# A change to a kernel

A Trainium2 kernel in raw Bass. Each change is traced through the code before it is run; then its result is given, and at the end why.

## The inputs

From the reference program:

~~~python
D_MODEL = 1024
BATCH = 1
SEQ = 256
DEPTH = 1
HEAD_DIM = 64
N_Q_HEADS = 8
N_KV_HEADS = 2
WINDOW = 128
ATT_BLOCK = 128
N_BUCKETS = 32
MAX_DISTANCE = 128
REC_HEADS = 4
REC_KEY_DIM = 128
REC_VAL_DIM = 128
REC_CHUNK = 64
D_FF = 2816
PLE_DIM = 256
EPS = 1e-6
ATT_Q_W = N_Q_HEADS * HEAD_DIM
ATT_KV_W = N_KV_HEADS * HEAD_DIM
REC_K_W = REC_HEADS * REC_KEY_DIM
REC_V_W = REC_HEADS * REC_VAL_DIM
IN_W = ATT_Q_W + 2 * ATT_KV_W + 2 * REC_K_W + 2 * REC_V_W + 2 * D_MODEL
DEPTH_2 = 2
SB_HEADS = 8
SB_HEAD_DIM = 64
SB_WIDTH = SB_HEADS * SB_HEAD_DIM
RW_HEADS = 8
RW_HEAD_DIM = 64
RW_WIDTH = RW_HEADS * RW_HEAD_DIM
RW_DECAY_LORA = 64
RW_AAA_LORA = 64
RW_GATE_LORA = 160
RW_GN_EPS = 64e-5
RW_IN = 3 * RW_WIDTH + RW_DECAY_LORA + RW_AAA_LORA + RW_GATE_LORA
HYB_IN = 3 * SB_WIDTH + RW_IN
HYB_OUT = SB_WIDTH + RW_WIDTH
MLA_HEADS = 16
MLA_NOPE = 64
MLA_ROPE = 32
MLA_V = 64
MLA_Q_RANK = 384
MLA_KV_RANK = 256
MLA_DOWN = MLA_Q_RANK + MLA_KV_RANK + MLA_ROPE
def setup_inputs(seed=0):
    out = dict(first_inputs(seed))
    for name, value in second_inputs(seed + 1).items():
        if name != "x":
            out[name + "_2"] = value
    return out
def setup_inputs(seed=0):
    import zlib
    import numpy as np
    out = dict(_drawn_inputs(seed))
    spreads = {}
    factors = {'rec_norm': 3.056,
     'norm_ple': 5.269,
     'ffn_conv_b_2': 8.0,
     'ple_gate_norm_2': 5.81,
     'rw_w2_2': 3.13,
     'rw_a0_2': 4.102,
     'rw_k_k_2': 4.266,
     'rw_k_a_2': 3.017,
     'rw_ln_w_2': 3.019,
     'rw_ln_b_2': 8.0,
     'mla_q_norm_2': 8.0,
     'mla_kv_norm_2': 5.951}
    for name, (base, spread) in spreads.items():
        noise = np.random.default_rng([zlib.crc32(name.encode()), seed]).standard_normal(out[name].shape)
        drawn = base * np.exp(spread * noise) if base else spread * noise
        out[name] = __import__('jax').numpy.asarray(drawn.astype(out[name].dtype))
    for name, factor in factors.items():
        out[name] = (out[name] * factor).astype(out[name].dtype)
    return out
~~~

## The kernel

This version passes the check below. Parts that the changes do not touch are left out, as marked.

~~~python
from contextlib import ExitStack
import numpy as np
import concourse.bass as bass
from concourse import mybir
F32 = mybir.dt.float32
F32R = mybir.dt.float32r
I32 = mybir.dt.int32
U8 = mybir.dt.uint8
ALU = mybir.AluOpType
ACT = mybir.ActivationFunctionType
AX = mybir.AxisListType
P = 128
SEQ = 256
TT = SEQ // P
D = 1024
KD = D // P
F = 2816
KF = F // P
GROUPS = KF // 2
BAY = 2048
BAYS = 6
# ... lines 22 to 25 left out
class Signal:
    def __init__(self, ctx, nc, name, book, new):
        self.sem = ctx.enter_context(nc.semaphore(name))
        self.name, self.book, self.new, self.count = name, book, new, 0
    def inc(self, *event, by=1):
        self.count += by
        assert (self.name, event) not in self.new, (self.name, event)
        self.new[self.name, event] = self.count
        return self.sem, by
    def at(self, *event):
        if self.book:
            return self.sem, self.book[self.name, event]
        return self.sem, 1
    def last(self):
        return self.sem, self.count
# ... lines 41 to 43 left out
        self.count = since + per * times
    def at_group(self, i, f, g, *event):
        if not self.book:
            return self.sem, 1
        first = g if g < 4 or g == GROUPS - 1 else 2 + g % 2
        per = self.book[self.name, ("per", f)]
        value = self.book[self.name, (f, first, *event)] + (g - first) // 2 * per
        return self.sem, value if i is None else i * per + value
# ... lines 52 to 62 left out
        both = masks[:, len(LEVELS) + n]
# ... lines 64 to 117 left out
def column_blocks(w, starts, width=256):
# ... lines 119 to 155 left out
    for n, (key, _) in enumerate(MIX_COLUMNS):
        if key[0] == "ri":
            out["mix_in"][n] = evens_first(out["mix_in"][n], 256).reshape(P, -1)
    for n, (key, _) in enumerate(HYB_COLUMNS):
# ... lines 160 to 176 left out
def in_halves(t):
    return t.rearrange("p (a b) -> p b a" if len(t.shape) == 2 else "p k (a b) -> p k b a", a=2)
def two_halves(t):
    return t.rearrange("p (a b) -> p a b" if len(t.shape) == 2 else "p k (a b) -> p k a b", a=2)
def back_in_order(t):
    return t.rearrange("p (b a) -> p a b" if len(t.shape) == 2 else "p k (b a) -> p k a b", a=2)
def build(nc, I, scratch, out, book):
    new = {}
    ctx = ExitStack()
    with ctx:
        def sb(name, shape, dt=F32):
            return ctx.enter_context(nc.sbuf_tensor(name, shape, dt))
        def signal(name):
            return Signal(ctx, nc, name, book, new)
# ... lines 191 to 198 left out
        rb = sb("norm_factors", [P, SEQ])
# ... lines 200 to 203 left out
        gpad = sb("conv_input", [P, 2, 2, SEQ + 2])
# ... lines 205 to 215 left out
        def carve_split(at, name, *shape):
            end = at + int(np.prod(shape))
            assert end <= ARENA, end
            return nc.alloc_sbuf_tensor_at(name, [P, *shape], F32R, offset=arena_byte + 4 * at), end
        def carve(at, *shape):
            end = at + int(np.prod(shape))
            assert end <= ARENA, end
            view = arena[:, at:end]
            names = "abcd"[:len(shape)]
            if len(shape) > 1:
                view = view.rearrange(f"p ({' '.join(names)}) -> p {' '.join(names)}", **dict(zip(names, shape)))
            return view, end
        hidT, at = carve(0, 2, 2, SEQ)
        gatev, at = carve(at, 2, 2, SEQ)
        gluT, at = carve(at, 2, 2, SEQ)
        glu2, at = carve(at, 2, 2, SEQ)
# ... lines 232 to 239 stand in the diff
        ps = ctx.enter_context(nc.psum_tensor("ps", [P, 8, 512], F32))
        column = vector_places()
        def col(name, j=0):
            if name == "norm_ffn1":
                return first_gains[:, j:j + 1]
            return cols[:, column[name] + j:column[name] + j + 1]
        chunks, plan = {}, []
        def chunk(key, view, rows=slice(0, P)):
            chunks[key] = len(chunks)
# ... lines 249 to 254 left out
        def ffn_chunks(f):
            first = len(chunks)
            plan.append(("ffn", f, I[f"{f}_in"].rearrange("n p c -> p n c"), I[f"{f}_out"].rearrange("n p c -> p n c")))
            for n in range(3 * GROUPS):
                chunks[f, n] = first + n
        ffn_chunks("ffn1")
        rows_chunks("ple1_proj")
        for n, (key, _) in enumerate(MIX_COLUMNS):
# ... lines 263 to 298 left out
        halves_in = {kind: signal(f"first_{kind}_half_in") for kind in ("gate", "up")}
# ... lines 300 to 310 left out
        mean_ready = signal("mean_squares_ready")
        rstd_ready = signal("rstd_ready")
        sums_p = signal("squares_added")
        diag_ready = signal("diagonals_ready")
        spread_p = signal("factors_spread")
        rb_ready = signal("factors_kept")
        gained = signal("h_times_gain")
        folded = signal("squares_folded")
        emb_p = signal("embedding_projected")
        emb_a = signal("embedding_kept")
# ... lines 321 to 326 stand in the diff
        hid_ready = signal("hidden_ready")
        hid_hi_ready = signal("hidden_first_part_ready")
        hid_lo_ready = signal("hidden_second_part_ready")
        w_hi_ready = signal("weights_first_part_ready")
        w_lo_d = signal("weights_second_part_by_vector")
        x_hi_a = signal("x_first_part_by_scalar")
        x_lo_d = signal("x_second_part_by_vector")
        acc_ready = signal("projection_ready")
        stored = signal("output_stored")
        out_a = signal("output_by_scalar")
# ... lines 337 to 345 left out
        orec, _ = carve(at - 2 * RH * SEQ, TT, 512)
        osq, _ = carve(at - RH * SEQ, TT, 512)
# ... lines 348 to 359 left out
        late_hi, _ = carve_split(ARENA - 2 * BAY, "gate_weights_first_parts", 2, BAY)
        mT, _ = carve(0, KD, SEQ)
        mix_out_hi = [late_hi[:, 0], late_hi[:, 1], carve_split(17664, "mix_out_first_parts_2", BAY)[0][:],
                      carve_split(2048, "mix_out_first_parts_3", BAY)[0][:]]
# ... lines 364 to 399 left out
        pgate, _ = carve(0, KD, SEQ)
        sqg, _ = carve(4096, KD, SEQ)
        outb, _ = carve(4096, TT, D)
# ... lines 403 to 418 left out
        G, _ = carve(0, 2, 8, 4, P)
# ... lines 420 to 435 left out
        M1, _ = carve(at, 4, 4, HALF)
# ... lines 437 to 439 left out
        rs, _ = carve(at - 2048 - 2048, 8, 64)
        us, _ = carve(at - 2048 - 2048 + 512, 8, 64)
        s0, _ = carve(14080, RWT, 2, 64)
        yv, _ = carve(at - 2048 - 2048 + 1024, 2, 8, 64)
# ... lines 444 to 448 left out
        ysq, _ = carve(at - 3072, 2, 8, 64)
# ... lines 450 to 455 left out
        row_heads, _ = carve(12544, RWT, P)
        heads_in = signal("row_heads_in")
        key_rows, _ = carve(13056, SEQ)
# ... lines 459 to 480 left out
        hyb_hi, _ = carve_split(16128, "hybrid_weights_first_parts", 2, BAY)
        hyb_hi0, _ = carve_split(23296, "first_hybrid_weights_first_parts", BAY)
        esq0, _ = carve(20224, KD, SEQ)
        HYB_CHUNKS = [("wk", 0), ("wk", 1), ("wr", 0), ("wr", 1), "lora_in", "lora_in_tail", ("wv", 0), ("wv", 1),
                      ("sq", 0), ("sq", 1), ("sk", 0), ("sk", 1), ("sv", 0), ("sv", 1)]
        def hyb_views(m):
            c, width = chunks[HYB_CHUNKS[m]] % BAYS, 32 if HYB_CHUNKS[m] == "lora_in_tail" else 256
# ... lines 488 to 515 left out
        down_hi, _ = carve_split(4096, "downward_weights_first_parts", 2, BAY)
# ... lines 517 to 553 left out
        def wait_up(eng, bank_no, event):
            eng.wait_ge(*(up_a if bank_no % 2 == 0 else up_d).at(*event))
        def keep_up(eng, parity, split, turned, between=None):
# ... lines 557 to 561 left out
            for (n, t), b in UQ.items():
                if b % 2 == parity:
                    eng.wait_ge(*used_up_to(("uq", n)))
# ... lines 565 to 572 left out
            for (n, t, half), b in UKV.items():
                if b % 2 == parity:
                    eng.wait_ge(*used_up_to(("ukv", n)))
# ... lines 576 to 579 left out
                    if (n, t) == (0, 1):
                        ins.then_inc(*done.inc("first heads"))
# ... lines 582 to 588 left out
        def bank(b, n=512):
            return ps[:, b, 0:n]
        def used_up_to(key, i=None):
            n = chunks[key] + 1
            return used.sem, n if i is None else i * BAYS + n
        def wait_weights(eng, key, i=None):
            c = chunks[key]
            count = 16 * (c // BAYS + 1)
            eng.wait_ge(landed[c % BAYS].sem, count if i is None else i * 16 + count)
# ... lines 598 to 604 left out
        def wait_split(eng, signals, f, kind, g, i=None):
            step = {"gate": max(g - 1, 0), "up": g, "out": min(g + 1, GROUPS - 1)}[kind]
            for s in signals:
                eng.wait_ge(*s.at_group(i, f, step, kind, g - step))
        def wait_hidden(eng, signal, f, g, i=None):
            eng.wait_ge(*(signal.at_group(i, f, g + 1, "before") if g < GROUPS - 1 else signal.at(f, "last")))
# ... lines 611 to 619 left out
        def ffn_chunk(kind, g):
            if kind == "out":
                return 3 * g + 4 if g < GROUPS - 1 else 3 * GROUPS - 1
            return 3 * g - (g > 0) + (kind == "up")
        LOOP0, ROUNDS = 2, (GROUPS - 3) // 2
        @block.sync
        def _(sp):
# ... lines 627 to 642 left out
            for kind, key, *rest in plan:
# ... lines 644 to 649 left out
                def group_load(n, i=None):
# ... lines 651 to 653 left out
                    else:
                        first = (kind == "up") * GROUPS + g
# ... lines 656 to 678 left out
        def _(pe):
            def weights(key, i=None):
                c = chunks[key]
                count = 16 * (c // BAYS + 1)
                pe.wait_ge(landed[c % BAYS].sem, count if i is None else i * 16 + count)
            def through(mm, key, i=None):
                if i is None:
                    assert not book or used.count == chunks[key], (key, used.count, chunks[key])
                mm.then_inc(*used.inc(key))
            def add_pair(src, q, b):
                for k in (2 * q, 2 * q + 1):
                    for t in range(TT):
                        mm = nc.tensor.matmul(ps[:, b, t:t + 1], src[:, k, t * P:(t + 1) * P], ones[:, 0:1],
                                              start=(k + t == 0), stop=(k == KD - 1), skip_group_check=True)
# ... lines 693 to 704 left out
            def add_weighted_squares(n, b):
                for k in range(KD):
                    if k % 2 == 0:
                        pe.wait_ge(*squared.at(n, k // 2))
                    for t in range(TT):
                        mm = nc.tensor.matmul(ps[:, b, 2 * t:2 * t + 2], sq[:, k, t * P:(t + 1) * P], gain_pairs[:, k],
                                              start=(k + t == 0), stop=(k == KD - 1), skip_group_check=True)
# ... lines 712 to 718 left out
            def embed(stage, n, b0, pairs):
# ... lines 720 to 730 left out
                if PAIRS - 1 in pairs:
                    through(mm, key)
            def embedding_kept(eng, stage, q):
                eng.wait_ge(*emb_a.at(stage, q))
            by_halves = (in_halves(x_hi[:]), in_halves(x_lo[:]))
            def first_features(f, dst, hi, lo, one_bank, xs=by_halves):
                for q in range(PAIRS):
                    pe.wait_ge(*x_hi_a.at(f, q))
                    for j in range(2):
                        for k in (2 * q, 2 * q + 1):
                            for w in (hi, lo):
                                nc.tensor.matmul(dst[j], w[:, k, j * P:(j + 1) * P], xs[0][:, k],
                                                 start=(k == 0 and w is hi and not (one_bank and j)), stop=False, skip_group_check=True)
                for q in range(PAIRS):
                    pe.wait_ge(*x_lo_d.at(f, q))
                    for j in range(2):
                        for k in (2 * q, 2 * q + 1):
                            mm = nc.tensor.matmul(dst[j], hi[:, k, j * P:(j + 1) * P], xs[1][:, k], start=False, stop=(k == KD - 1),
                                                  skip_group_check=True)
                return mm
            def half_features(f, kind, half, dst, hi, lo):
                ks = range(4 * half, 4 * half + 4)
                event = ("half",) if half == 0 else ()
                pe.wait_ge(*w_hi_ready.at(f, 0, kind, 0, *event))
                for k in ks:
# ... lines 756 to 762 stand in the diff
                    for j in range(2):
                        nc.tensor.matmul(dst[j], hi[:, k, j * P:(j + 1) * P], in_halves(x_lo[:, k]), start=False, stop=False, skip_group_check=True)
                pe.wait_ge(*w_lo_d.at(f, 0, kind, 0, *event))
                for j in range(2):
# ... lines 767 to 778 stand in the diff
                    gate, up = (f, ffn_chunk("gate", g)), (f, ffn_chunk("up", g))
# ... lines 780 to 786 stand in the diff
                        return
                    if g == 0:
# ... lines 789 to 806 stand in the diff
                                spread(f, 1)
                                if f == "ffn1":
                                    pe.wait_ge(tab_in.sem, 32)
                                    pe.wait_ge(*zeros.at("tab"))
                                    nc.tensor.matmul(ps[0:AH, 3, 0:384], tab[:], hot[:], start=True, stop=True).then_inc(*bias_p.inc("t"))
                        through(mm, key, i)
                def out_of_hidden(g, i=None):
                    key = (f, ffn_chunk("out", g))
                    hi, lo = (t.rearrange("p (a b) -> p a b", a=2) for t in split_views(f, "out", g)[1:])
                    def add(tile, n, w, x):
                        for j in range(2):
                            mm = nc.tensor.matmul(ps[:, tile // 2, tile % 2 * SEQ:(tile % 2 + 1) * SEQ], w[:, j, tile * P:(tile + 1) * P],
                                                  in_halves(x[:, g % 2, j]), start=(g == 0 and n + j + tile % 2 == 0),
                                                  stop=(g == GROUPS - 1 and n == 2 and j == 1), skip_group_check=True)
                        return mm
                    wait_split(pe, (w_hi_ready,), f, "out", g, i)
                    wait_hidden(pe, hid_hi_ready, f, g, i)
                    if g == 0:
                        wait_hidden(pe, hid_lo_ready, f, g, i)
# ... lines 826 to 828 left out
                        wait_split(pe, (w_lo_d,), f, "out", g, i)
                        for tile in range(KD):
                            mm = add(tile, 2, lo, hid_hi)
                    elif g == GROUPS - 1:
                        wait_split(pe, (w_lo_d,), f, "out", g, i)
# ... lines 834 to 836 left out
                        wait_hidden(pe, hid_lo_ready, f, g, i)
# ... lines 838 to 841 left out
                    else:
                        wait_hidden(pe, hid_lo_ready, f, g, i)
                        wait_split(pe, (w_lo_d,), f, "out", g, i)
# ... lines 845 to 847 left out
                    through(mm, key, i)
# ... lines 849 to 853 left out
                with pe.Fori(0, ROUNDS) as i:
                    since = used.count
# ... lines 856 to 858 left out
                    used.repeated(f, since, ROUNDS)
# ... lines 860 to 862 left out
            mixer_x = (in_halves(mixer_hi[:]), in_halves(mixer_lo[:]))
            def wait_mix(m, rests=True):
                pe.wait_ge(*w_hi_ready.at(MIX_CHUNKS[m]))
                if rests:
                    wait_rests(MIX_CHUNKS[m])
                return mix_views(m)[1:]
            def wait_rests(key):
                pe.wait_ge(*w_lo_d.at(key))
            def mix_features(m, b):
# ... lines 872 to 874 left out
                else:
                    for j in range(2):
                        mm = split_features(ps[:, b, j * SEQ:(j + 1) * SEQ], hi, lo, j, mixer_x,
# ... lines 878 to 889 left out
            def wait_hyb(m):
                pe.wait_ge(*w_hi_ready.at(HYB_CHUNKS[m]))
# ... lines 892 to 894 left out
            def hyb_features(m, b):
# ... lines 896 to 898 left out
                elif HYB_CHUNKS[m] == "lora_in_tail":
                    mm = split_features(ps[0:32, b, 0:SEQ], hi, lo, 0, mixer_x, 32, lambda: wait_rests(HYB_CHUNKS[m]))
# ... lines 901 to 921 left out
            def project_rows(name, srcT, key, at_chunk={}):
                for n in range(4):
# ... lines 924 to 927 left out
                    for tile in range(KD):
                        for j in range(2):
                            k = 2 * n + j
                            mm = nc.tensor.matmul(ps[:, tile // 2, tile % 2 * SEQ:(tile % 2 + 1) * SEQ], w[:, j, tile * P:(tile + 1) * P],
                                                  srcT(k) if callable(srcT) else srcT[:, k], start=(k + tile % 2 == 0), stop=(k == KD - 1),
                                                  skip_group_check=True)
# ... lines 934 to 1101 left out
            def hyb():
# ... lines 1103 to 1276 left out
                def from_state(b, c, n, j):
                    nc.tensor.matmul(ps[:, b, of_pair(j)], AR[:, j, c, n], s0[:, j].rearrange("p a d -> p (a d)"), start=(j == 0), stop=False,
                                     skip_group_check=True)
                def rhs(c, heads):
                    for hd in heads:
                        if c and hd % 2 == 0:
                            from_state(4, c, 0, hd // 2)
                        mm = nc.tensor.matmul(ps[:, 4, of_head(hd)], G[:, c, hd, 2], vtok[:, c, of_head(hd)], start=(c + hd == 0), stop=True,
                                              skip_group_check=True)
                    if 7 in heads:
                        mm.then_inc(*sol_p.inc("rhs", c))
                def unknowns(c):
# ... lines 1289 to 1291 left out
                    for hd in range(8):
                        mm = nc.tensor.matmul(ps[:, 6, of_head(hd)], YX[:, c * 2 + hd // 4, hd % 4], rs[:, hd], start=(hd == 0), stop=True,
                                              skip_group_check=True)
                    mm.then_inc(*sol_p.inc("u", c))
                def next_state():
                    for j in range(RWT):
                        o = ps[:, 7, of_pair(j)]
                        nc.tensor.matmul(o, btok[:, of_pair(j)], us[:, 2 * j:2 * j + 2].rearrange("p a d -> p (a d)"), start=(j == 0), stop=False,
                                         skip_group_check=True)
# ... lines 1301 to 1359 left out
            def wait_mla(m):
                pe.wait_ge(*w_hi_ready.at(MLA_CHUNKS[m]))
                pe.wait_ge(*w_lo_d.at(MLA_CHUNKS[m]))
                return mla_views(m)[1:]
            def project_mla(n, tiles):
                if tiles[0] == 0:
                    pe.wait_ge(*w_hi_ready.at("mla_o", n))
                    pe.wait_ge(*w_lo_d.at("mla_o", n))
# ... lines 1368 to 1386 left out
            def mla():
# ... lines 1388 to 1441 left out
                for n in range(2):
                    hi, lo = wait_mla(6 + n)
                    for t in range(TT):
                        for half in range(2):
# ... lines 1446 to 1452 left out
                            if (n, t, half) == (1, 1, 0):
                                pe.wait_ge(*up_a.at("first heads"))
                                pe.wait_ge(*up_d.at("first heads"))
# ... lines 1456 to 1526 left out
        def _(act):
            def step(ins):
                ins.then_inc(*act_step.inc(act_step.count))
# ... lines 1530 to 1533 left out
            def first_parts(n, q, gain):
                act.wait_ge(*h_ready.at(n, q))
                for k in (2 * q, 2 * q + 1):
                    ins = nc.scalar.activation(x_hi[:, k], h[:, k], ACT.Copy, scale=col(gain, k))
# ... lines 1538 to 1549 left out
            def split_hidden(f, g, i, *event):
                if f.startswith("conv"):
                    act.wait_ge(*conv_out.at_group(i, f, g))
                    nc.scalar.activation(gatev[:, g % 2], gluT[:, g % 2], ACT.Gelu).then_inc(*gate_act.inc(f, *event))
                act.wait_ge(*hid_ready.at_group(i, f, g))
                nc.scalar.activation(hid_hi[:, g % 2], hidT[:, g % 2], ACT.Copy).then_inc(*hid_hi_ready.inc(f, *event))
            def split_weights(f, g, i=None, which=slice(0, None)):
                for kind, of in split_steps(g)[which]:
                    raw, hi, _ = split_views(f, kind, of)
                    c = ffn_chunk(kind, of)
                    wait_weights(act, (f, c), i)
                    if c >= HI_BAYS:
                        act.wait_ge(*used_up_to((f, c - HI_BAYS), i))
# ... lines 1563 to 1568 stand in the diff
                        split_weights(f, 1, which=slice(0, 1))
# ... lines 1570 to 1578 stand in the diff
                group(0)
                group(1)
# ... lines 1581 to 1587 stand in the diff
                        s.repeated(f, c, ROUNDS)
                if last:
                    last()
                group(GROUPS - 1)
                split_hidden(f, GROUPS - 1, None, "last")
            def keep(dst, b, key, *event, func=ACT.Copy):
                act.wait_ge(*used_up_to(key))
                src = ps[:, b].rearrange("p (a b) -> p a b", a=2)
                if key[0] != "ri":
                    dst, src = two_halves(dst), back_in_order(src)
                nc.scalar.activation(dst, src, func).then_inc(*proj_a.inc(*event))
# ... lines 1599 to 1609 left out
            def prep(m):
                raw, hi, _ = mix_views(m)
                wait_weights(act, MIX_CHUNKS[m])
                if m < 3:
                    act.wait_ge(*used_up_to(("ffn1", 3 * GROUPS - 3 + m)))
                elif m < len(MIX_SLOT):
                    act.wait_ge(*used_up_to(MIX_CHUNKS[m - (3 if m < 12 else 2)]))
                elif m < len(MIX_SLOT) + 2:
                    act.wait_ge(*att_d.at("biased", AH - 1))
                else:
                    act.wait_ge(*used_up_to(MIX_CHUNKS[m - 2]))
                nc.scalar.activation(hi, raw, ACT.Copy).then_inc(*w_hi_ready.inc(MIX_CHUNKS[m]))
            def mix1():
                for q in range(PAIRS):
                    act.wait_ge(*x_d.at("mix1", q))
                    nc.scalar.activation(mixer_hi[:, 2 * q:2 * q + 2], sq[:, 2 * q:2 * q + 2], ACT.Copy).then_inc(*x_hi_a.inc("mix1", q))
# ... lines 1626 to 1679 left out
                def first_parts_of_rows(n):
                    raw, hi, _ = mix_out_views(n)
                    wait_weights(act, ("mix_out", n))
                    if n == 0:
                        act.wait_ge(*used_up_to(MIX_CHUNKS[-1]))
                    nc.scalar.activation(hi, raw, ACT.Copy).then_inc(*w_hi_ready.inc("mix_out", n))
                for n in range(2):
                    first_parts_of_rows(n)
                for n in range(4):
                    act.wait_ge(*att_d.at("merged", n))
                    p = slice(2 * n, 2 * n + 2)
                    nc.scalar.activation(mixer_hi[:, p], mT[:, p], ACT.Copy).then_inc(*x_hi_a.inc("mix_out", n))
                for n in range(2, 4):
                    first_parts_of_rows(n)
            def turned_probs(hd):
# ... lines 1695 to 1697 left out
                nc.scalar.activation(pbT[:, hd % 3], ps[:, 4 + hd % 2, 0:384], ACT.Copy).then_inc(*att_a.inc("turned", hd))
            def keep_embedding(stage, q):
                act.wait_ge(*(emb_p.at(stage, q) if q < PAIRS - 1 else used_up_to((f"{stage}_proj", 0))))
            def embedding(stage, b0, gain=None, pairs=range(PAIRS)):
                for q in pairs:
                    keep_embedding(stage, q)
                    if gain is None:
                        nc.scalar.activation(emb[:, 2 * q:2 * q + 2], ps[:, b0 + q].rearrange("p (a s) -> p a s", a=2), ACT.Copy).then_inc(*emb_a.inc(stage, q))
# ... lines 1706 to 1713 left out
            def prep_mla(m):
                raw, hi, _ = mla_views(m)
                wait_weights(act, MLA_CHUNKS[m])
                if m < 2:
                    act.wait_ge(*used_up_to((FFN_BEFORE["ple20"], 3 * GROUPS - 1)))
                elif m == 2:
                    act.wait_ge(*used_up_to(("ple20_gate", 3)))
                elif m >= 5:
                    act.wait_ge(*used_up_to(MLA_CHUNKS[m - 3]))
                nc.scalar.activation(hi, raw, ACT.Copy).then_inc(*w_hi_ready.inc(MLA_CHUNKS[m]))
            def prep_hyb(m):
                raw, hi, _ = hyb_views(m)
                wait_weights(act, HYB_CHUNKS[m])
                if 0 < m < 3:
                    act.wait_ge(*used_up_to(("ple1_gate", 3)))
                elif m >= 3:
                    act.wait_ge(*used_up_to(HYB_CHUNKS[m - 3]))
                nc.scalar.activation(hi, raw, ACT.Copy).then_inc(*w_hi_ready.inc(HYB_CHUNKS[m]))
            def ple(stage, gain, each_pair):
                def split_gate(n):
# ... lines 1734 to 1736 left out
                    act.wait_ge(*used_up_to((f"{stage}_gate", 0) if n == 3 else (FFN_BEFORE[stage], 3 * GROUPS - 3 + n)))
                    nc.scalar.activation(hi, raw, ACT.Copy).then_inc(*w_hi_ready.inc(key))
# ... lines 1739 to 1762 left out
            def hyb():
# ... lines 1764 to 1767 left out
                for q in range(PAIRS):
                    act.wait_ge(*x_d.at("hyb", q))
                    nc.scalar.activation(mixer_hi[:, 2 * q:2 * q + 2], sq[:, 2 * q:2 * q + 2], ACT.Copy).then_inc(*x_hi_a.inc("hyb", q))
                embedding("ple20", 0, "ple_norm0", range(1, PAIRS))
                def keep_rw(key, tile, b, tiles=2, rows=P):
                    act.wait_ge(*used_up_to(key))
                    if key == ("wk", 0):
                        act.wait_ge(*mix_g.at("zero"))
                    nc.scalar.activation(two_halves(pfT[0:rows, tile:tile + tiles, 1:]),
                                         back_in_order(ps[0:rows, b, 0:tiles * SEQ].rearrange("p (a b) -> p a b", a=tiles)), ACT.Copy).then_inc(*rw_in.inc(key))
                def keep_stick(name, n, b, dst, scale=1.0):
                    act.wait_ge(*used_up_to((name, n)))
# ... lines 1780 to 1782 left out
                    nc.scalar.activation(dst, src, ACT.Copy, scale=scale).then_inc(*stick_in.inc(name, n))
# ... lines 1784 to 1809 left out
                for key, dst, b, bias_name, event in (("w2", lw, 4, "w0", "decay"), ("a2", aT, 6, "a0", "rate")):
                    act.wait_ge(*used_up_to(key))
# ... lines 1812 to 2016 left out
            for half in range(2):
                nc.scalar.activation(outb[:, 0, half * 512:(half + 1) * 512], bank(half), ACT.Copy, scale=rstd[:, 0:1]).then_inc(*out_a.inc(half))
# ... lines 2019 to 2022 left out
        def _(pool):
            def step(ins):
                ins.then_inc(*pool_step.inc(pool_step.count))
# ... lines 2026 to 2030 left out
            nc.gpsimd.memset(gpad[:, :, :, 0:2], 0.0).then_inc(*zeros.inc("gpad"))
# ... lines 2032 to 2051 left out
            def hyb():
# ... lines 2053 to 2063 left out
                def before(t, *event):
# ... lines 2065 to 2068 left out
                    ins.then_inc(*stick_g.inc(*event))
# ... lines 2070 to 2116 left out
        def _(dve):
            v = nc.vector
            def step(ins):
                ins.then_inc(*dve_step.inc(dve_step.count))
# ... lines 2121 to 2173 left out
            def added(key, scale, last):
                def update(q, part):
                    dve.wait_ge(*(acc_ready.at(key, q) if q < PAIRS - 1 else used_up_to(last)))
                    projected = ps[:, MLA_OUT_BANK[q] if key == "mla" else q].rearrange("p (a s) -> p a s", a=2)
                    if key in FFN_STAGES or key in ("mla", "mix1"):
                        for k in range(2):
                            ins = v.scalar_tensor_tensor(two_halves(part)[:, k], back_in_order(projected)[:, k], scale, two_halves(part)[:, k], ALU.mult, ALU.add)
                        return ins
                    return v.scalar_tensor_tensor(part, projected, scale, part, ALU.mult, ALU.add)
# ... lines 2183 to 2190 left out
            def keep_factors(*n, b, dst=rb):
                dve.wait_ge(*spread_p.at(*n))
                v.tensor_copy(dst[:], ps[:, b, 0:SEQ]).then_inc(*rb_ready.inc(*n))
            def rest_of_mix(m):
                raw, hi, lo = mix_views(m)
                dve.wait_ge(*w_hi_ready.at(MIX_CHUNKS[m]))
                v.tensor_tensor(lo, raw, hi, ALU.subtract).then_inc(*w_lo_d.inc(MIX_CHUNKS[m]))
            def rest_of_hyb(m):
                raw, hi, lo = hyb_views(m)
                dve.wait_ge(*w_hi_ready.at(HYB_CHUNKS[m]))
                v.tensor_tensor(lo, raw, hi, ALU.subtract).then_inc(*w_lo_d.inc(HYB_CHUNKS[m]))
            def rest_of_gate(stage, n):
                key = (f"{stage}_gate", n)
                raw, hi, lo = ple_views(key)
                dve.wait_ge(*w_hi_ready.at(key))
                v.tensor_tensor(lo, raw, hi, ALU.subtract).then_inc(*w_lo_d.inc(key))
            def rest_of_mla(m):
                raw, hi, lo = mla_views(m)
                dve.wait_ge(*w_hi_ready.at(MLA_CHUNKS[m]))
                v.tensor_tensor(lo, raw, hi, ALU.subtract).then_inc(*w_lo_d.inc(MLA_CHUNKS[m]))
# ... lines 2211 to 2220 left out
            def by_token(t):
                return t.rearrange("p (a b) -> p a b", a=2).unsqueeze(1).to_broadcast([P, 2, 2, P])
            def rest_of_hidden(f, g, i, *event):
                wait_hidden(dve, hid_hi_ready, f, g, i)
                v.tensor_tensor(hid_lo[:, g % 2], hidT[:, g % 2], hid_hi[:, g % 2], ALU.subtract).then_inc(*hid_lo_ready.inc(f, *event))
            def rest_of_weights(f, g, i=None, which=slice(0, None)):
                for kind, of in split_steps(g)[which]:
                    raw, hi, lo = split_views(f, kind, of)
                    dve.wait_ge(*w_hi_ready.at_group(i, f, g, kind, of - g))
                    v.tensor_tensor(lo, raw, hi, ALU.subtract).then_inc(*w_lo_d.inc(f, g, kind, of - g))
            def ffn(f, conv, between=None):
                def group(g, i=None):
                    if g:
                        if g > 1:
# ... lines 2235 to 2251 stand in the diff
                        dve.wait_ge(*glu_in.at_group(i, f, g, "up"))
                        v.tensor_tensor(hidT[:, s], gluT[:, s], hidT[:, s], ALU.mult).then_inc(*hid_ready.inc(f, g))
                        return
                    layer = f[-1]
# ... lines 2256 to 2262 stand in the diff
                                        tap(f"conv_b{layer}", j), ALU.mult, ALU.add).then_inc(*conv_out.inc(f, g, j, 0))
                    for j in range(2):
                        dve.wait_ge(*conv_out.at_group(i, f, g, j, 0))
                        v.scalar_tensor_tensor(gluT[:, s, j], gpad[:, s, j, 1:1 + SEQ], tap(f"conv_w{layer}1", j),
                                               glu2[:, s, j], ALU.mult, ALU.add).then_inc(*conv_out.inc(f, g, j, 1))
                    for j in range(2):
                        dve.wait_ge(*conv_out.at_group(i, f, g, j, 1))
# ... lines 2270 to 2276 stand in the diff
                group(0)
                group(1)
# ... lines 2279 to 2285 stand in the diff
                        s.repeated(f, c, ROUNDS)
                group(GROUPS - 1)
                rest_of_hidden(f, GROUPS - 1, None, "last")
                if f == "ffn1":
                    gains_of_pairs()
            def keep(dst, b, key, *event, scale=None):
                dve.wait_ge(*used_up_to(key))
                dst, src = two_halves(dst), back_in_order(ps[:, b].rearrange("p (a b) -> p a b", a=2))
                if scale is None:
                    v.tensor_copy(dst, src).then_inc(*proj_d.inc(*event))
                else:
                    v.tensor_scalar(dst, src, scale, None, ALU.mult).then_inc(*proj_d.inc(*event))
            def mix1():
# ... lines 2299 to 2320 left out
                for n in range(2):
                    rest_of_mix(8 + n)
                    keep(aqT[:, 2 * n:2 * n + 2], 2 + n, ("aq", n), "aq", n, scale=0.125)
# ... lines 2324 to 2326 left out
                dve.wait_ge(*used_up_to("akv"))
                v.tensor_copy(two_halves(akT[:, 0]), back_in_order(ps[:, 0, 0:SEQ])[:, ::-1, ::-1]).then_inc(*proj_d.inc("akT"))
                v.tensor_copy(two_halves(vT), back_in_order(ps[:, 0, SEQ:2 * SEQ])[:, ::-1, ::-1]).then_inc(*proj_d.inc("akv"))
# ... lines 2330 to 2341 left out
                sink = sinkb[:].unsqueeze(2).to_broadcast([P, AH, 2])
# ... lines 2343 to 2383 left out
                for t in range(TT):
                    v.tensor_tensor(orec[:, t].rearrange("p (a b) -> p a b", a=RH), ps[:, 6 + t].rearrange("p (a b) -> p a b", a=RH),
                                    rstd[:, 4 * t:4 * t + 4].unsqueeze(2).to_broadcast([P, RH, P]), ALU.mult).then_inc(*rec_d.inc("normed", t))
# ... lines 2387 to 2394 left out
                def rest_of_rows(n):
                    raw, hi, lo = mix_out_views(n)
                    dve.wait_ge(*w_hi_ready.at("mix_out", n))
                    v.tensor_tensor(lo, raw, hi, ALU.subtract).then_inc(*w_lo_d.inc("mix_out", n))
# ... lines 2399 to 2403 left out
                for n in range(4):
                    dve.wait_ge(*(att_p.at("att_proj", n) if n < 3 else used_up_to(("att_proj", 1))))
# ... lines 2406 to 2409 left out
                for n in range(4):
                    dve.wait_ge(*(att_p.at("rec_proj", n) if n < 3 else used_up_to(("rec_proj", 1))))
# ... lines 2412 to 2429 left out
            def ple(stage, gain):
# ... lines 2431 to 2438 left out
                def scale(n):
                    dve.wait_ge(*used_up_to((f"{stage}_gate", n)))
                    v.tensor_tensor(two_halves(pgate[:, 2 * n:2 * n + 2]), back_in_order(ps[:, 4 + n].rearrange("p (a s) -> p a s", a=2)), by_token(rb[:]),
                                    ALU.mult).then_inc(*ple_d.inc(stage, n))
# ... lines 2443 to 2449 left out
                def scale_last(j):
                    dve.wait_ge(*(used_up_to((f"{stage}_gate", 3)) if j else gate_p.at(stage)))
# ... lines 2452 to 2483 left out
            def hyb():
# ... lines 2485 to 2497 left out
                v.tensor_copy(rb[:], ps[:, 6, SEQ:2 * SEQ]).then_inc(*rb_ready.inc("block1"))
# ... lines 2499 to 2558 left out
                two = lambda t: t.rearrange("p a (c s) -> p (a c) s", c=2)
# ... lines 2560 to 2760 left out
            for kind in ("gate", "up"):
                raw, hi, lo = split_views("ffn1", kind, 0)
                for half in range(2):
                    event = ("ffn1", 0, kind, 0, *(() if half else ("half",)))
# ... lines 2765 to 2817 left out
    _, book = program({})
    nc, _ = program(book)
    r = run_bass_kernel_spmd(nc, [{f"in_{n}": a for n, a in arrays.items()}], core_ids=[0])
    return r.results[0]["out"]
~~~

## The check

Each version is built for the chip and then run in the instruction-level simulator with its race detector on. The run must end, and the outputs must be finite and agree with the reference within bounds. A version can fail by a data race, a semaphore race, a deadlock, NaN or inf, wrong values, a read of memory that it has not written, or a refusal by the build. The simulator fills memory that was never written with NaN and refuses most reads of bytes that still belong to an earlier tile.

## Change 1, to the kernel above

~~~diff
--- before.py
+++ after.py
@@ -232,8 +232,8 @@
         start_at = at
         split_at = 10240
         w_hi, split_at = carve_split(split_at, "weights_first_parts", HI_BAYS, BAY)
-        x_hi, split_at = carve_split(split_at, "x_first_part", KD, SEQ)
-        x_lo, split_at = carve_split(split_at, "x_second_part", KD, SEQ)
+        x_parts, split_at = carve_split(split_at, "x_both_parts", 2, KD, SEQ)
+        x_hi, x_lo = x_parts[:, 0], x_parts[:, 1]
         hid_hi, split_at = carve_split(split_at, "hidden_first_part", 2, 2, SEQ)
         hid_lo, split_at = carve_split(split_at, "hidden_second_part", 2, 2, SEQ)
         ident = mats[:, 0]
@@ -321,6 +321,9 @@
         emb_sq = signal("embedding_squared")
         emb_d = signal("embedding_scaled")
         glu_in = signal("gate_scaled")
+        halves_added = signal("product_halves_added")
+        second_half_kept = signal("second_halves_kept")
+        second_halves, _ = carve(8192, 2, 2, SEQ)
         x_d = signal("xT_by_vector")
         gate_act = signal("gate_activated")
         conv_out = signal("conv_ready")
@@ -756,7 +759,7 @@
                     if kind == "gate" and k % 2 == 0:
                         pe.wait_ge(*x_hi_a.at(f, k // 2))
                     for j in range(2):
-                        nc.tensor.matmul(dst[j], hi[:, k, j * P:(j + 1) * P], in_halves(x_hi[:, k]), start=(kind == "gate" and k == 0), stop=False, skip_group_check=True)
+                        nc.tensor.matmul(dst[j], hi[:, k, j * P:(j + 1) * P], in_halves(x_hi[:, k]), start=(k == 0), stop=False, skip_group_check=True)
                 for k in ks:
                     if kind == "gate" and k % 2 == 0:
                         pe.wait_ge(*x_lo_d.at(f, k // 2))
@@ -767,12 +770,22 @@
                     for k in ks:
                         mm = nc.tensor.matmul(dst[j], lo[:, k, j * P:(j + 1) * P], in_halves(x_hi[:, k]), start=False, stop=(k == KD - 1), skip_group_check=True)
                 return mm
-            def split_features(dst, hi, lo, j, xs=by_halves, width=P, wait_rests=None):
+            def split_features(dst, hi, lo, j, xs=by_halves, width=P, wait_rests=None, fresh=True):
                 for n, (w, x) in enumerate(((hi, xs[0]), (hi, xs[1]), (lo, xs[0]))):
                     if n == 2 and wait_rests:
                         wait_rests()
                     for k in range(KD):
-                        mm = nc.tensor.matmul(dst, w[:, k, j * P:j * P + width], x[:, k], start=(n + k == 0), stop=(n == 2 and k == KD - 1))
+                        mm = nc.tensor.matmul(dst, w[:, k, j * P:j * P + width], x[:, k], start=(fresh and n + k == 0), stop=(n == 2 and k == KD - 1),
+                                              skip_group_check=not fresh)
+                return mm
+            def both_parts(dst, hi, lo, j, wait_rests):
+                for k in range(KD):
+                    nc.tensor.matmul(dst, hi[:, k, j * P:(j + 1) * P], x_parts[:, :, k].rearrange("p c (a b) -> p c b a", a=2), start=(k == 0), stop=False,
+                                     skip_group_check=True)
+                if wait_rests:
+                    wait_rests()
+                for k in range(KD):
+                    mm = nc.tensor.matmul(dst[:, 0:SEQ], lo[:, k, j * P:(j + 1) * P], in_halves(x_hi[:, k]), start=False, stop=(k == KD - 1), skip_group_check=True)
                 return mm
             def ffn(f):
                 def into_hidden(g, i=None):
@@ -780,7 +793,7 @@
                     parts = {kind: [t.rearrange("p (a b) -> p a b", a=KD) for t in split_views(f, kind, g)[1:]] for kind in ("gate", "up")}
                     if g == 0 and f == "ffn1":
                         for n, key in enumerate((gate, up)):
-                            dst = [ps[:, 4 + j, n * SEQ:(n + 1) * SEQ] for j in range(2)]
+                            dst = [ps[:, 4 + 2 * n + j, 0:SEQ] for j in range(2)]
                             for half in range(2):
                                 mm = half_features(f, ("gate", "up")[n], half, dst, *parts[("gate", "up")[n]])
                             through(mm, key)
@@ -789,18 +802,21 @@
                         wait_split(pe, (w_hi_ready, w_lo_d), f, "gate", 0)
                         through(first_features(f, [ps[:, 4 + j, 0:SEQ] for j in range(2)], *parts["gate"], False), gate)
                         wait_split(pe, (w_hi_ready,), f, "up", 0)
-                        split_features(ps[:, 4, SEQ:2 * SEQ], *parts["up"], 0, wait_rests=lambda: wait_split(pe, (w_lo_d,), f, "up", 0))
+                        split_features(ps[:, 6, 0:SEQ], *parts["up"], 0, wait_rests=lambda: wait_split(pe, (w_lo_d,), f, "up", 0))
                         add_folded(f, b=0)
-                        through(split_features(ps[:, 5, SEQ:2 * SEQ], *parts["up"], 1), up)
+                        through(split_features(ps[:, 7, 0:SEQ], *parts["up"], 1), up)
                         return
-                    if g >= 2:
-                        pe.wait_ge(*hid_ready.at_group(i, f, g - 2))
                     for n, key in enumerate((gate, up)):
                         kind = ("gate", "up")[n]
                         wait_split(pe, (w_hi_ready,), f, kind, g, i)
+                        if g > 1:
+                            pe.wait_ge(*halves_added.at_group(i, f, g - 1, kind))
                         for j in range(2):
-                            mm = split_features(ps[:, 4 + 2 * (g % 2) + j, n * SEQ:(n + 1) * SEQ], *parts[kind], j,
-                                                wait_rests=None if j else lambda: wait_split(pe, (w_lo_d,), f, kind, g, i))
+                            rests = None if j else lambda: wait_split(pe, (w_lo_d,), f, kind, g, i)
+                            if g > 1:
+                                mm = both_parts(ps[:, 4 + 2 * n + j], *parts[kind], j, rests)
+                            else:
+                                mm = split_features(ps[:, 4 + 2 * n + j, SEQ:2 * SEQ], *parts[kind], j, wait_rests=rests, fresh=False)
                             if f == "ffn1" and g == 1 and (n, j) == (0, 0):
                                 add_folded(f, b=0)
                             if g == 1 and (n, j) == (0, int(f == "ffn1")):
@@ -1563,6 +1579,10 @@
                     nc.scalar.activation(hi, raw, ACT.Copy).then_inc(*w_hi_ready.inc(f, g, kind, of - g))
                     if g >= 2 and kind == "up":
                         split_hidden(f, g - 1, i, g, "before")
+            def keep_second_halves(f, g, i, kind):
+                n = int(kind == "up")
+                act.wait_ge(*used_up_to((f, ffn_chunk(kind, g)), i))
+                nc.scalar.activation(two_halves(second_halves[:, n]), back_in_order(ps[:, 4 + 2 * n:6 + 2 * n, SEQ:2 * SEQ]), ACT.Copy).then_inc(*second_half_kept.inc(f, g, kind))
             def ffn(f, conv, between=None, last=None):
                 def group(g, i=None):
                     if g == 0:
@@ -1570,9 +1590,14 @@
                     elif g == 1:
                         split_weights(f, 1, which=slice(1, 2))
                         split_hidden(f, 0, None, 1, "before")
-                        split_weights(f, 1, which=slice(2, None))
                     else:
-                        split_weights(f, g, i)
+                        split_weights(f, g, i, slice(0, 2))
+                    if g:
+                        if g > 1:
+                            keep_second_halves(f, g, i, "gate")
+                        split_weights(f, g, i, slice(2, None))
+                        if g > 1:
+                            keep_second_halves(f, g, i, "up")
                     if not conv:
                         act.wait_ge(*glu_in.at_group(i, f, g))
                         nc.scalar.activation(gatev[:, g % 2], gluT[:, g % 2], ACT.Sigmoid).then_inc(*gate_act.inc(f, g))
@@ -1581,7 +1606,7 @@
                 if between:
                     between()
                 with act.Fori(0, ROUNDS) as i:
-                    since = [(s, s.count) for s in (gate_act, w_hi_ready, hid_hi_ready)]
+                    since = [(s, s.count) for s in (gate_act, w_hi_ready, hid_hi_ready, second_half_kept)]
                     group(2, i)
                     group(3, i)
                     for s, c in since:
@@ -2235,17 +2260,36 @@
                             rest_of_weights(f, g, i, slice(0, 1))
                         rest_of_hidden(f, g - 1, i, g, "before")
                         rest_of_weights(f, g, i, slice(1, None))
-                    two = slice(4 + 2 * (g % 2), 6 + 2 * (g % 2))
                     s = g % 2
-                    first, second = back_in_order(ps[:, two, 0:SEQ]), back_in_order(ps[:, two, SEQ:2 * SEQ])
+                    first, second = (hidT[:, s], gpad[:, s, :, 2:2 + SEQ]) if conv else (gluT[:, s], hidT[:, s])
+                    def keep_products(kind):
+                        dst, banks = ((first, slice(4, 6)), (second, slice(6, 8)))[kind == "up"]
+                        if g == 1:
+                            dve.wait_ge(*used_up_to((f, ffn_chunk(kind, 1))))
+                            v.tensor_copy(two_halves(dst), back_in_order(ps[:, banks, SEQ:2 * SEQ])).then_inc(*halves_added.inc(f, 1, kind))
+                            return
+                        dve.wait_ge(*second_half_kept.at_group(i, f, g, kind))
+                        v.tensor_tensor(two_halves(dst), back_in_order(ps[:, banks, 0:SEQ]), two_halves(second_halves[:, int(kind == "up")]),
+                                        ALU.add).then_inc(*halves_added.inc(f, g, kind))
+                    def scale(dst, kind, *event):
+                        if g == 0:
+                            banks = slice(6, 8) if kind == "up" else slice(4, 6)
+                            ins = v.tensor_tensor(two_halves(dst), back_in_order(ps[:, banks, 0:SEQ]), by_token(rb[:]), ALU.mult)
+                        else:
+                            dve.wait_ge(*halves_added.at_group(i, f, g, kind))
+                            ins = v.tensor_tensor(dst, dst, rb[:].unsqueeze(1).to_broadcast([P, 2, SEQ]), ALU.mult)
+                        ins.then_inc(*glu_in.inc(f, g, *event))
                     if g >= 2:
                         dve.wait_ge(*used_up_to((f, ffn_chunk("out", g - 2)), i))
-                    dve.wait_ge(*used_up_to((f, ffn_chunk("up", g)), i))
                     if g == 0:
+                        dve.wait_ge(*used_up_to((f, ffn_chunk("up", g)), i))
                         dve.wait_ge(*rb_ready.at(f))
+                    else:
+                        keep_products("gate")
+                        keep_products("up")
                     if not conv:
-                        v.tensor_tensor(two_halves(gluT[:, s]), first, by_token(rb[:]), ALU.mult).then_inc(*glu_in.inc(f, g))
-                        v.tensor_tensor(two_halves(hidT[:, s]), second, by_token(rb[:]), ALU.mult).then_inc(*glu_in.inc(f, g, "up"))
+                        scale(first, "gate")
+                        scale(second, "up", "up")
                         dve.wait_ge(*gate_act.at_group(i, f, g))
                         v.tensor_tensor(gluT[:, s], gluT[:, s], gatev[:, s], ALU.mult).then_inc(*conv_out.inc(f, g))
                         dve.wait_ge(*conv_out.at_group(i, f, g))
@@ -2256,7 +2300,7 @@
                     def tap(name, j):
                         c = column[name] + 2 * g + j
                         return cols[:, c:c + 1] if i is None else cols[:, bass.ds(i * 4 + c, 1)]
-                    v.tensor_tensor(two_halves(gpad[:, s, :, 2:2 + SEQ]), second, by_token(rb[:]), ALU.mult).then_inc(*glu_in.inc(f, g))
+                    scale(second, "up")
                     dve.wait_ge(*glu_in.at_group(i, f, g))
                     for n, j in enumerate(range(2)):
                         v.tensor_scalar(glu2[:, s, j], gpad[:, s, j, 2:2 + SEQ], tap(f"conv_w{layer}2", j),
@@ -2270,7 +2314,7 @@
                         ins = v.scalar_tensor_tensor(gluT[:, s, j], gpad[:, s, j, 0:SEQ], tap(f"conv_w{layer}0", j),
                                                      gluT[:, s, j], ALU.mult, ALU.add)
                     ins.then_inc(*conv_out.inc(f, g))
-                    v.tensor_tensor(two_halves(hidT[:, s]), first, by_token(rb[:]), ALU.mult).then_inc(*glu_in.inc(f, g, "up"))
+                    scale(first, "gate", "up")
                     wait_hidden(dve, gate_act, f, g, i)
                     dve.wait_ge(*glu_in.at_group(i, f, g, "up"))
                     v.tensor_tensor(hidT[:, s], gatev[:, s], hidT[:, s], ALU.mult).then_inc(*hid_ready.inc(f, g))
@@ -2279,7 +2323,7 @@
                 if between:
                     between()
                 with dve.Fori(0, ROUNDS) as i:
-                    since = [(s, s.count) for s in (glu_in, conv_out, hid_ready, hid_lo_ready, w_lo_d)]
+                    since = [(s, s.count) for s in (glu_in, halves_added, conv_out, hid_ready, hid_lo_ready, w_lo_d)]
                     group(2, i)
                     group(3, i)
                     for s, c in since:
~~~

### Trace

**1. The hunks.**
- Allocation: `x_hi` and `x_lo` become views of one tensor, `x_parts` [P, 2, 8, 256], with the same bytes.
- New signals `halves_added` and `second_half_kept`; new buffer `second_halves` in arena words 8192..9215.
- `half_features`: `start=(k == 0)` for gate and up alike.
- `split_features` gains `fresh`; new `both_parts` writes a whole 512-column bank.
- TensorE `into_hidden`: gate uses banks 4, 5 and up uses banks 6, 7. Group 0 writes columns 0:256, group 1 columns 256:512, groups ≥ 2 both halves. The `hid_ready(g-2)` wait is replaced by `halves_added(g-1, kind)`.
- ScalarE: `keep_second_halves` copies PSUM columns 256:512 for g > 1; `split_weights` is cut around it; the loop's `since` list is extended.
- - VectorE: `keep_products`, with its own `used_up_to` wait at g = 1, and `scale`; the old `used_up_to(up, g)` wait moves under `if g == 0`; `since` is extended.

**2. Space and operands.** `x_parts` is 2·8·256 = 4096 words, equal to the two old tensors. `second_halves` holds 1024 words and ends at 9216, below `split_at = 10240`. The first carves fill 0..4095. Whether an FFN-time buffer occupies 8192..9215 lies in left-out lines. The moving operand of `both_parts` is [P, 2, 128, 2] = 512 elements into one bank, which meets the 512-column limit. The add in `keep_products` takes one PSUM input and one SBUF input, which is legal. The ScalarE source spans two banks as [P, 2, 2, 128], matching `two_halves(second_halves[:, n])`.

**3. Written-bits.** The Trainium skill, "PSUM — Partial Sum Buffer", states that a starting matmul clears the bits of the whole bank, and that a later non-starting matmul overwrites where the bit is clear.
- g = 0: each of banks 4..7 gets `start` at k = 0 (`half_features`, `first_features` with `one_bank=False`, `split_features` fresh). Columns 256:512 are left clear.
- g = 1: `fresh=False`, so the first matmul overwrites columns 256:512 and the rest add. Correct.
- g ≥ 2: `start=(k == 0)` covers 512 columns, and the `lo` matmuls add onto 0:256. The sum hi·x_hi + lo·x_hi + hi·x_lo is formed by `keep_products`.

The arithmetic holds.

**4. Semaphore counts in the loop.** GROUPS = 11, ROUNDS = 4: the loop covers g = 2..9, then g = 10. `halves_added` counts 1, 2 at g = 1, then 4 per round. TensorE at g = 2, trip i, calls `at_group(i, f, 1, kind)`: first = 1, value 1 (gate), total 4i + 1. For i = 1 the real group is 4 and needs group 3's gate: counts run g2 = 3, 4 and g3 = 5, 6, so 5 = 4 + 1 agrees. At g = 10, `at_group(None, f, 9, "gate")` gives first = 3 and 5 + 3·4 = 17; group 9's gate is 2·9 − 1 = 17. `second_half_kept` follows the same pattern from g = 2, with `per` recorded through `since`. All values agree.

**5. Does TensorE at g ≥ 2 overwrite unread PSUM?** For g ≥ 3 it waits on `halves_added(g-1, kind)`. That add waited on `second_half_kept(g-1, kind)`, so both readers are finished. For g = 2 it waits on the copy of group 1. Group 0's `scale` reads precede it on VectorE, followed by `dve.wait_ge(*glu_in.at_group(i, f, g, "up"))`, the later of the two `glu_in` increments. ScalarE and VectorE reads of one bank are separated by `second_half_kept`. The add writes a different bank pair's worth of work than TensorE, which is then in the other pair or waiting. Closed by those waits.

**6. Does TensorE at g = 1 share banks with VectorE at g = 0?** In the old code group 0 used `two = slice(4, 6)` and group 1 used banks `4 + 2 * (g % 2) + j` = 6, 7, so they were disjoint. In the new code:
- VectorE g = 0 waits on `used_up_to(up, 0)` and `rb_ready.at(f)`, then `scale` reads `ps[:, 4:6, 0:SEQ]` and `ps[:, 6:8, 0:SEQ]`.
- TensorE g = 1 writes `ps[:, 4 + 2 * n + j, SEQ:2 * SEQ]`, the same four banks on all 128 partitions.

Among the waits TensorE has at g = 1 are these:
- `wait_split(w_hi_ready, gate, 1)`: step 0, from ScalarE's group 0.
- `wait_split(w_lo_d, gate, 1)`: step 0.
- For up: step 1, `w_hi_ready` from ScalarE `split_weights(f, 1, which=slice(1, 2))`, placed before `split_hidden(f, 0, ...)`, so ahead of ScalarE's wait on `hid_ready(0)`.
- `halves_added` is skipped by `if g > 1`.

**7. The order of events for ffn1.** TensorE issues gate j = 0 (bank 4), then `add_folded`, then `spread(f, 1)` at `(n, j) == (0, 1)` after bank 5. `rb_ready` follows the spread through `keep_factors`, which waits on `spread_p`. So the gate writes of group 1 to banks 4, 5 finish before VectorE's reads, if `rb_ready.at(f)` hangs on this spread; the call itself is left out. After the spread and the `tab` matmul into bank 3 TensorE starts up j = 0 into bank 6. Its first 16 matmuls (n = 0, 1) wait only on `w_hi_ready(up, 1)`. `wait_rests` comes at n = 2. VectorE, released by `rb_ready`, runs `scale(first, "gate")` and then `scale(second, "up", "up")`, which reads banks 6, 7 columns 0:256.

Is there an edge between that read and those 16 matmuls?
- TensorE to VectorE: the next TensorE increment after them is `through(mm, up)` of group 1, and VectorE waits on it only in `keep_products` of g = 1, after the read.
- VectorE to TensorE: `w_lo_d(up, step 1)` guards only n = 2. ScalarE's `w_hi_ready` for up 1 follows its group 0 tail, `act.wait_ge(*glu_in.at_group(i, f, g))` and the Sigmoid, provided that step is the `slice(1, 2)` one. That value is the increment of `scale(first, "gate")`, which reads banks 4, 5. It does not cover `scale(second, "up", "up")`, the next increment.

Both the bank 6 matmuls and the bank 6, 7 read are therefore released by the gate scale and are unordered.

**8. Does the disjoint column range save it?** The same page says a TensorE write and a VectorE read on one bank and quadrant collide even at disjoint columns, and that guarding goes by bank. A 512-element PSUM read starts at once, while the matmuls wait on a Sigmoid and a weight copy, so the read probably ends first in time; no semaphore says so.

**9. Other FFNs.** The spread is at `(0, 0)`. The gate j = 1 matmuls into bank 5 follow it with no wait (`rests` is None for j = 1), while VectorE, released by `rb_ready`, reads banks 4, 5 in non-conv or banks 6, 7 first in conv. In conv the gate `scale` of banks 4, 5 waits on nothing from those matmuls. This is a second unordered pair, likely overlapping in time.

**10. Deadlock and `second_halves` reuse.** ScalarE's copy for group g follows `used_up_to(kind, g)`, which follows TensorE's wait on `halves_added(g-1, kind)`, so the earlier add has read the buffer. ScalarE's gate copy sits after `split_weights(slice(0, 2))`, which supplies up g, and before step 2 (gate g+1). No cycle shows in the printed lines.

**11. Forecast.** Values, counts and written-bits are consistent. The first fault is group 1's TensorE writes into banks that VectorE reads for group 0, with no ordering: banks 6, 7 in every FFN, and bank 5 too in the later FFNs. The missing edge exists on every schedule. The expected failure is a PSUM bank conflict reported as a data race; a pass needs detection by byte only.

Verdict before the run: it fails with a data race (chance of passing: 22 in 100).

### Result

The version failed with a data race.

~~~text
PsumBankConflict: PSUM bank conflict (core 0): DVE READ(ps) and the earlier PE WRITE(ps) both use PSUM bank 6, partitions 0-31, and nothing orders them: the earlier instruction is PE instruction #183 and engine DVE is only synchronized with PE instructions through #163.
Prior Instruction I-776 :  PE Matmult out=[dt.float32@ps_set+3328:[[4096, 128], [1, 256]]] in=[dt.float32r@x_both_parts_53_set+768:[[4096, 128], [1, 128], [128, 2]], dt.float32r@weights_second_parts_49_set+6912:[[12288, 128], [1, 128]]] start_tensor_calc=False stop_tensor_calc=False tile_size=(128, 128) tile_position=(0, 0) 
Current Instruction I-9838 : DVE TensorTensor out=[dt.float32@arena_set:[[26368, 128], [1, 512]]] in=[dt.float32@ps_set+3072:[[4096, 128], [512, 2], [1, 2], [2, 128]], dt.float32@norm_factors_set:[[256, 128], [0, 2], [1, 256]]] op=AluOpType.mult  update:S[gate_scaled]++1
~~~

## Trying a fix

Step 7's pair: PE #183, k = 3 of the second-parts pass, writes bank 6; the DVE TensorTensor is group 0's `scale(second, "up", "up")`. The pair in step 9 is the same slip. TensorE needs a wait on that scale, and the spread must follow both gate tiles.

~~~diff
--- before.py
+++ after.py
@@ -812,4 +812,6 @@
                         if g > 1:
                             pe.wait_ge(*halves_added.at_group(i, f, g - 1, kind))
+                        elif kind == "up":
+                            pe.wait_ge(*glu_in.at(f, 0, "up"))
                         for j in range(2):
                             rests = None if j else lambda: wait_split(pe, (w_lo_d,), f, kind, g, i)
@@ -820,5 +822,5 @@
                             if f == "ffn1" and g == 1 and (n, j) == (0, 0):
                                 add_folded(f, b=0)
-                            if g == 1 and (n, j) == (0, int(f == "ffn1")):
+                            if g == 1 and (n, j) == (0, 1):
                                 spread(f, 1)
                                 if f == "ffn1":
~~~

With the spread after both gate tiles, `rb_ready` orders group 1's writes to banks 4 and 5 before group 0's reads; the `glu_in` wait orders both scales before banks 6 and 7 are written. Those scales need only group 0's products and the spread, so no cycle appears. No count changes. The remaining risk is hidden: a later stage's use of banks 6, 7 or of words 8192..9215 in left-out lines. Chance of passing: 77 in 100.

The patched version passed the check.

The run confirms the two hunks together, not each alone, and no chip ran them; step 9's pair was reported by no run. The path from the spread to `rb_ready` runs through left-out lines, the body of `spread` and the `keep_factors` call, so the order on banks 4 and 5 cannot be read from the printed code alone. The patch cures the fault and keeps the layout. It gives up group 1's up products overlapping group 0's scales. In conv it over-waits: "need only group 0's products and the spread" is false there, as the gate scale behind the `"up"` event follows VectorE's `conv_out` waits.

## Why change 1 failed

The rule is in the message and in the Trainium skill, "PSUM — Partial Sum Buffer": two engines on one bank × quadrant collide even at disjoint columns, so an ordering has to go by bank × quadrant, not by column. In the original, bank parity, `4 + 2 * (g % 2) + j`, kept groups 0 and 1 apart.

A chip is exposed too: by that page, overlap raises `PSUM_COLLISION` and colliding reads mostly return wrong data.

The trace in hindsight. Steps 6 and 7 decided it. Step 6 erred on two sources. The `w_hi_ready` for up 1 does not come from `split_weights(f, 1, which=slice(1, 2))`, since in the non-conv case that call follows ScalarE's wait on the gate scale, while VectorE's subtract, which needs that signal and precedes the message's `lo` matmul, does not stand between VectorE's two scales; it likely comes from the `slice(0, 1)` call in ScalarE's group 0. That call signals step 1 events, so the step 0 signal for gate 1 likely comes from a left-out line ahead of it.

Step 7 erred in "released by the gate scale": the message lists a `lo` matmul into bank 6, past the 16 that step 7 names, before the read, and VectorE's subtract does not stand between its two scales, so neither `w_hi_ready` nor `w_lo_d` for up 1 waited on the gate scale. The claim rested on a guess about the left-out `split_steps`; the `rb_ready` link rested on a left-out call.

Step 5 erred in "The add writes a different bank pair's worth of work": the add reads PSUM and writes SBUF. Step 8 took over step 7's error in letting the matmuls wait on a Sigmoid, and erred in "the read probably ends first in time": the write is the earlier instruction. The result settles step 11's doubt: the check goes by bank and quadrant, not by byte. Step 9's second pair stays unconfirmed, as no message reported it; the patched version orders it by moving the spread behind both gate tiles.

To carry over. When a change moves matmul outputs so that consecutive groups share PSUM banks at different columns, list for each bank and 32-partition quadrant every engine's access, prologue groups included, and find an order by semaphores between each pair from two different engines. A wait guarded by a condition like `if g > 1` leaves the first groups relying on another order or on bank separation that may be gone.
